# A change to a kernel

A Trainium2 kernel in raw Bass. Each change is traced through the code before it is run; then its result is given, and at the end why.

## The inputs

From the reference program:

~~~python
D_MODEL = 1024
BATCH = 1
SEQ = 1024
DEPTH = 2
DEC_BATCH = 8
DEC_SEQ = 8
PAST_LEN = 256
PAGE_SIZE = 128
N_HEADS_A = 8
HEAD_DIM = 64
WIDTH_A = N_HEADS_A * HEAD_DIM
N_GROUPS_B = 8
GROUP_DIM = 64
WIDTH_B = N_GROUPS_B * GROUP_DIM
CHUNK = 128
Q_BLOCK = 128
EPS = 1e-6
IN_COLS = 4 * WIDTH_A + N_HEADS_A + 3 * WIDTH_B + 2 * D_MODEL
kernel_name = "fox_gmlp_gated_hybrid_step"
_drawn_inputs = setup_inputs
def setup_inputs(seed: int = 0) -> dict:
    key = jax.random.key(seed)
    ks = jax.random.split(key, 20)
    n_pages = PAST_LEN // PAGE_SIZE
    n_used = DEC_BATCH * n_pages
    n_pool = n_used + n_used // 4
    f32 = jnp.float32
    nrm = lambda k, shape, s: jax.random.normal(k, shape, f32) * s
    page_table = jax.random.permutation(ks[0], n_pool)[:n_used].reshape(DEC_BATCH, n_pages).astype(jnp.int32)
    return {
        "x_prompt": nrm(ks[1], (BATCH, SEQ, D_MODEL), 1.0),
        "x_sample": nrm(ks[2], (DEC_BATCH, DEC_SEQ, D_MODEL), 1.0),
        "cache_k": nrm(ks[3], (DEPTH, n_pool, PAGE_SIZE, N_HEADS_A, HEAD_DIM), 1.0),
        "cache_v": nrm(ks[4], (DEPTH, n_pool, PAGE_SIZE, N_HEADS_A, HEAD_DIM), 1.0),
        "cache_logf": jax.nn.log_sigmoid(3.0 + nrm(ks[5], (DEPTH, n_pool, PAGE_SIZE, N_HEADS_A), 1.0)),
        "page_table": page_table,
        "norm_g": 1.0 + nrm(ks[6], (DEPTH, D_MODEL), 0.05),
        "w_in": nrm(ks[7], (DEPTH, D_MODEL, IN_COLS), D_MODEL ** -0.5),
        "b_forget": 3.0 + nrm(ks[8], (DEPTH, N_HEADS_A), 0.5),
        "q_norm_g": 1.0 + nrm(ks[9], (DEPTH, HEAD_DIM), 0.05),
        "k_norm_g": 1.0 + nrm(ks[10], (DEPTH, HEAD_DIM), 0.05),
        "v_norm_g": 1.0 + nrm(ks[11], (DEPTH, WIDTH_B), 0.05),
        "w_s": nrm(ks[12], (DEPTH, N_GROUPS_B, CHUNK, CHUNK), CHUNK ** -0.5),
        "b_s": 1.0 + nrm(ks[13], (DEPTH, N_GROUPS_B, CHUNK), 0.1),
        "w_proj_a": nrm(ks[14], (DEPTH, WIDTH_A, D_MODEL), WIDTH_A ** -0.5),
        "w_proj_b": nrm(ks[15], (DEPTH, WIDTH_B, D_MODEL), WIDTH_B ** -0.5),
        "w_out": nrm(ks[16], (DEPTH, D_MODEL, D_MODEL), D_MODEL ** -0.5),
    }
def setup_inputs(seed=0):
    import zlib
    import numpy as np
    out = dict(_drawn_inputs(seed))
    spreads = {}
    factors = {'cache_logf': 3.064, 'q_norm_g': 8.0}
    for name, (base, spread) in spreads.items():
        noise = np.random.default_rng([zlib.crc32(name.encode()), seed]).standard_normal(out[name].shape)
        drawn = base * np.exp(spread * noise) if base else spread * noise
        out[name] = __import__('jax').numpy.asarray(drawn.astype(out[name].dtype))
    for name, factor in factors.items():
        out[name] = (out[name] * factor).astype(out[name].dtype)
    return out
~~~

## The kernel

This version passes the check below. Parts that the changes do not touch are left out, as marked.

~~~python
import concourse.bass as bass
from concourse import mybir
from contextlib import ExitStack
F32 = mybir.dt.float32
F32R = mybir.dt.float32r
I32 = mybir.dt.int32
ALU = mybir.AluOpType
ACT = mybir.ActivationFunctionType
AX = mybir.AxisListType
P = 128
D = 1024
KT = D // P
SEQ, DEPTH, DB, DT, PAST = 1024, 2, 8, 8, 256
NS_TOK = DB * DT
NTOK = SEQ + NS_TOK
H, HD = 8, 64
WA = H * HD
PAIRS = H // 2
NT = SEQ // P + 1
# ... lines 20 to 36 left out
        self.nc, self.tag, self.at = nc, tag, start
# ... lines 38 to 49 left out
        last = nc.tensor.matmul(out, sl, mh, start=False, stop=stop and i == n - 1)
# ... lines 51 to 53 left out
def rows_phase(nc, l, g, project, sem):
    R = Region(nc, "wo" if project else "in", g.free_rows if project else g.free)
    tag = "w" if project else "i"
    S = lambda n: sem(f"{tag}_{n}")
# ... lines 58 to 62 left out
    if project:
        NW, NST = 16, 4
# ... lines 65 to 78 left out
    with nc.Block() as block:
        @block.sync
        def _(sp):
            src = g.gains[0:1, :] if not project else g.gains[bass.ds(l + 1, 1), :]
            sp.dma_start(gain[:, :], src.to_broadcast([P, D])).then_inc(consts, 16)
# ... lines 84 to 113 left out
            sp.wait_ge(y_out[0], 16 * ((NT + 1) // 2))
            sp.wait_ge(y_out[1], 16 * (NT // 2))
# ... lines 116 to 217 left out
        def _(pe):
            def transposes(t):
# ... lines 220 to 222 left out
                for k in range(KT):
# ... lines 224 to 227 left out
            for t in range(NT):
                if project:
# ... lines 230 to 233 left out
                    for half in range(2):
                        for k in range(KT):
                            u = half * KT + k
# ... lines 237 to 241 left out
                            last = three(nc, yps[t % 2][half][0:ROWS[t], :],
                                         [(g.h_hi[:, k, r], g.h_lo[:, k, r], whi[:, u, :], wlo[:, u, :])],
                                         k == 0, k == KT - 1)
# ... lines 245 to 249 left out
            if project:
                transposes(NT - 1)
LAG = 2
FB = 2 * KT
NF = 4
class Filler:
    def __init__(self, plan):
        self.plan = plan
        self.pieces = [(b, c, half) for b in range(FB) for c in range(3) for half in range(2)]
        self.at = 0
# ... lines 260 to 263 left out
    def weights(self, upto):
        while self.split < min(upto, 2 * FB):
            self.plan.append(("G", self.split))
            self.split += 1
    def read(self, left):
        while len(self.unread) > left:
            f = self.unread.pop(0)
            self.plan.append(("E", f))
            self.unsaved.append(f)
    def spill(self, left):
        while len(self.unsaved) > left:
            self.plan.append(("D", self.unsaved.pop(0)))
    def half(self):
        if self.at == len(self.pieces):
            return
        b, c, half = self.pieces[self.at]
        if half == 0:
            self.read(1)
        self.plan.append(("P", b, c, half))
        self.at += 1
        self.open = half == 0
        if half:
            self.spill(0)
# ... lines 287 to 292 stand in the diff
        self.read(0)
    def end(self):
        while self.at < len(self.pieces):
            self.half()
        self.read(0)
        self.spill(0)
def attention_plan():
    plan = [("W", 0, k) for k in range(KT)]
    for t in range(NT):
        plan.append(("Z", 0, t))
        if t:
            plan.append(("X", 0, t - 1))
# ... lines 305 to 315 stand in the diff
    PER = 12
    def put(n, *steps):
        after.setdefault(n, []).extend(steps)
    for h in range(H):
        if h:
            put(PER * (h - 1), ("N", h))
# ... lines 322 to 324 left out
    for p in range(1, PAIRS):
        at = [2, 6, 10, 14, 18] if p == 1 else [3, 5, 7, 9, 11, 13, 15, 17, 19]
        for t, n in zip(range(NT - len(at), NT), at):
            n += 2 * PER * (p - 1)
            put(n, ("Z", p, t))
            if t and ("X", p, t - 1) not in plan:
                put(n, ("X", p, t - 1))
        put(n + 1, ("X", p, NT - 1))
        if p + 1 < PAIRS:
            for k in range(KT):
                put(n + 1 + k // 2, ("W", p + 1, k))
    steps = [(h, G, j) for h in range(H) for G in range(2) for j in range(4 * G + 4)]
    left = sum(2 * (s[0] == "Z") for v in after.values() for s in v) + len(fill.pieces) - fill.at
    total, spent = left, 0
# ... lines 339 to 344 stand in the diff
            if j == 4 * G + 3:
                plan.append(("O", h, G))
        for s in after.pop(n, []):
            if s[0] == "Z":
                fill.before_z()
                spent += 2
            plan.append(s)
        while spent < total * (n + 1) / (len(steps) + 1) and fill.at < len(fill.pieces):
            fill.half()
            spent += 1
    fill.end()
    assert not after
    return plan
def attention_phase(nc, l, g, sem):
    plan = attention_plan()
# ... lines 360 to 370 stand in the diff
    prob = R("prob", [P, NBLK * P])
    pt_hi, pt_lo = R("pthi", [P, LAG + 1, 512], F32R), R("ptlo", [P, LAG + 1, 512], F32R)
    decay = R("decay", [P, SEQ])
# ... lines 374 to 377 left out
    bf, ff = R("bf", [P, H]), R("ff", [P, NT * H])
    f1, f2, f3, f4 = (R(f"f{i}", [P, NT * H]) for i in range(4))
    assert R.at <= g.end, (R.at, g.end)
    zps, sps, tps, ops, xps = g.bank[0:2], g.bank[2:4], g.bank[4:6], g.bank[6], g.bank[7]
    ncum = prob[0:H, 0:SEQ]
    ones = prob[0:H, SEQ:2 * SEQ]
# ... lines 384 to 392 left out
    for s in plan:
        if s[0] == "X":
# ... lines 395 to 397 left out
    for s in plan:
        if s[0] == "Z":
            n += s[2] < PT_
            vlo_before[s] = n
# ... lines 402 to 408 stand in the diff
    f_ready, f_abs, f_exp, f_u, f_ln, f_done, f_out = S("f"), S("fabs"), S("fexp"), S("fu"), S("fln"), S("fd"), S("fo")
    c_ps, c_done, c_out, n_in = S("cps"), S("cd"), S("co"), S("nin")
    s_ready, s_taken, e_bias, e_done, p_ready = S("s"), S("st"), S("eb"), S("ed"), S("p")
    t_ready, t_hi, t_lo, v_done, o_done = S("t"), S("thi"), S("tlo"), S("v"), S("od")
    dve_own, pool_own = S("dve"), S("pool")
    units, loads = {}, []
    pool_lo, dve_lo = [], []
    for s in plan:
        if s[0] in ("W", "G"):
            units[s] = len(loads)
            loads.append(s)
            (dve_lo if s[0] == "W" and s[2] % 2 else pool_lo).append(s)
    lo_at = {s: i + 1 for of in (pool_lo, dve_lo) for i, s in enumerate(of)}
    bank_of, bank_before, users = {}, {}, []
    for s in plan:
        if s[0] == "Z" or s[0] == "P" and s[3] == 0:
# ... lines 425 to 427 left out
            users.append(s)
    def blk(i):
        return i * (i + 1) // 2 * P
    def before(kind, pair):
        heads = 2 * (pair + 1)
        return {"S": lambda: sum((i + 4) // 4 for i in range(PT_)) * heads,
                "V": lambda: 12 * heads}[kind]()
# ... lines 435 to 437 left out
    def wait_bank(eng, s):
        if s in bank_before:
            u = bank_before[s]
            if u[0] == "Z":
                eng.wait_ge(z_free, order[u] + 1)
            else:
                eng.wait_ge(p_taken, 3 * u[1] + u[2] + 1)
    def bank(s):
        return zps[bank_of[s]]
    with nc.Block() as block:
        @block.sync
        def _(sp):
            def load_w(u):
                if u >= NST:
                    wait_split(sp, loads[u - NST])
                slot = u % NST
                if loads[u][0] == "W":
                    p, k = loads[u][1:]
                    src = g.w_in[bass.ds(l, 1), k * P:(k + 1) * P, :].rearrange("a p n -> (a p) n")
                    sp.dma_start(stage[:, slot, 0:3 * P].rearrange("p (s n) -> p s n", s=3),
                                 src[:, 0:3 * WA].rearrange("p (s n) -> p s n", s=3)[:, :, p * P:(p + 1) * P])\
                      .then_inc(w_in[slot], 16)
                    sp.dma_start(stage[:, slot, 3 * P:WID], src[:, C_F:C_F + H]).then_inc(w_in[slot], 16)
                else:
                    b, half = divmod(loads[u][1], 2)
                    src = w_cols(g, l, 4 * half, (C_MA, C_MB)[b % 2] + b // 2 * P)
                    sp.dma_start(stage[:, slot, 0:2 * P].rearrange("p (k n) -> p k n", k=2),
                                 src[:, 0:2, :]).then_inc(w_in[slot], 16)
                    sp.dma_start(stage[:, slot, 2 * P:512].rearrange("p (k n) -> p k n", k=2),
                                 src[:, 2:4, :]).then_inc(w_in[slot], 16)
            for u in range(NST):
                load_w(u)
# ... lines 470 to 475 left out
            for s in plan:
                if s[0] in ("W", "G"):
                    if units[s] + NST < len(loads):
                        load_w(units[s] + NST)
                elif s[0] == "D":
# ... lines 481 to 487 stand in the diff
                    q = slice(HD * (h % 2), HD * (h % 2) + HD)
                    sp.wait_ge(o_done, oi + 1)
                    sp.dma_start(g.a_dram[q, h // 2, 512 * G:512 * G + 512], ao[q, oi % 2, :]).then_inc(a_out[oi % 2], 16)
                elif s[0] == "Z":
# ... lines 492 to 505 left out
                elif s[0] == "F":
# ... lines 507 to 511 left out
                elif s[0] == "C":
# ... lines 513 to 515 left out
                elif s[0] == "N":
                    h = s[1]
                    if h:
                        sp.wait_ge(s_taken, before("S", 0) // 2 * h)
                    sp.dma_start(decay[:, :], g.ncum_dram[h:h + 1, :].to_broadcast([P, SEQ])).then_inc(n_in, 16)
            last = count["Z"]
# ... lines 522 to 529 stand in the diff
            for s in plan:
                kind = s[0]
                if s == ("Z", 0, 0):
                    act.wait_ge(consts, 80)
                    nc.scalar.activation(gqk[:, 0:P], gqk[:, 0:P], ACT.Copy, scale=HD ** -0.5).then_inc(gq_r, 1)
                if kind == "W":
# ... lines 536 to 538 left out
                    if p and k < KT - 1:
                        act.wait_ge(w_used, (KT - 1) * (p - 1) + k + 1)
                    elif p:
                        act.wait_ge(z_ready, NT * p)
                    nc.scalar.activation(whi[:, k, :], stage[:, u % NST, 0:WID], ACT.Copy).then_inc(w_hi, 1)
                elif kind == "G":
                    u, fu = units[s], s[1]
                    act.wait_ge(w_in[u % NST], 32 * (u // NST + 1))
                    if fu >= NF:
                        b, half = divmod(fu - NF, 2)
                        act.wait_ge(p_full if half else p_used, 3 * b + 3 if half else b + 1)
                    nc.scalar.activation(fhi[:, fu % NF, :], stage[:, u % NST, :], ACT.Copy).then_inc(w_hi, 1)
                elif kind == "E":
                    f = s[1]
# ... lines 553 to 561 stand in the diff
                    zi, n = order[s], ROWS[t]
                    act.wait_ge(z_ready, zi + 1)
                    if zi >= 2:
                        act.wait_ge(kv_out[zi % 2], 32 * (zi // 2))
                        act.wait_ge(z_free, zi - 1)
                    nc.scalar.activation(zc[0:n, zi % 2, :], bank(s)[0:n, 0:3 * P], ACT.Copy).then_inc(z_copied, 1)
                    if t < PT_:
                        if p >= 2:
                            act.wait_ge(v_done, before("V", p - 2))
                        nc.scalar.activation(v_hi[:, p % 2, t, :], bank(s)[:, 2 * P:3 * P], ACT.Copy).then_inc(vhi_r, 1)
                    else:
                        nc.scalar.activation(g.v_s[:, p * P:(p + 1) * P], bank(s)[0:n, 2 * P:3 * P],
                                             ACT.Copy).then_inc(vhi_r, 1)
                elif kind == "X":
# ... lines 576 to 585 left out
                elif kind == "F":
# ... lines 587 to 608 left out
                elif kind == "O":
# ... lines 610 to 612 left out
                    act.wait_ge(v_done, order[("V", h, G, 4 * G + 3)] + 1)
                    if oi >= 2:
                        act.wait_ge(a_out[oi % 2], 16 * (oi // 2))
                    nc.scalar.activation(ao[q, oi % 2, :], ops[q, :], ACT.Copy).then_inc(o_done, 1)
        @block.gpsimd
        def _(pool):
# ... lines 619 to 624 left out
            for s in plan:
                if s == ("Z", 0, 0):
# ... lines 627 to 638 left out
                elif s[0] == "Z":
# ... lines 640 to 647 left out
                    if zi >= 2:
                        pool.wait_ge(kv_out[zi % 2], 32 * (zi // 2))
                        pool.wait_ge(x_ready, min(zi - 1, count["X"]))
# ... lines 651 to 667 left out
        def _(dve):
# ... lines 669 to 675 left out
            for n, s in enumerate(plan):
# ... lines 677 to 715 left out
                elif kind == "F":
                    dve.wait_ge(f_ready, NT)
# ... lines 718 to 773 left out
        def _(pe):
            for s in plan:
# ... lines 776 to 791 left out
                elif kind == "P":
# ... lines 793 to 805 left out
                    if half:
                        last.then_inc(p_full, 1)
                    elif c == 2:
                        last.then_inc(p_used, 1)
# ... lines 810 to 827 left out
                elif kind == "S":
# ... lines 829 to 832 left out
                    pe.wait_ge(x_lo, xlo_before[("X", h // 2, i)])
# ... lines 834 to 860 left out
                elif kind == "V":
# ... lines 862 to 866 left out
                    pe.wait_ge(vlo_r, vlo_before[("Z", h // 2, j)])
# ... lines 868 to 878 left out
def spatial_phase(nc, l, g, sem):
    R = Region(nc, "sg", g.free_gate)
    S = lambda n: sem(f"s_{n}")
    NST = 4
# ... lines 883 to 903 left out
    with nc.Block() as block:
        @block.sync
        def _(sp):
# ... lines 907 to 922 left out
            for t in range(NT):
                if t == NT - 1:
                    sp.wait_ge(vb_r, NT)
# ... lines 926 to 929 left out
            sp.wait_ge(out, 16 * (NT + 1))
        @block.scalar
        def _(act):
# ... lines 933 to 937 left out
            for t in range(NT):
# ... lines 939 to 955 left out
                nc.scalar.activation(thv[0:n, :], sqv[0:n, :], ACT.Tanh, scale=GC * GS).then_inc(th_r, 1)
# ... lines 957 to 967 left out
        def _(pool):
# ... lines 969 to 976 left out
            for u in range(0, KT, 2):
                pool.wait_ge(w_hi, u + 1)
                split_units(nc, nc.gpsimd, u, stage, whi, wlo, NST, KT).then_inc(w_lo, 1)
# ... lines 980 to 982 left out
            pool.wait_ge(cst2, 16 * DB)
# ... lines 984 to 992 left out
        def _(dve):
# ... lines 994 to 1011 left out
            for u in range(1, KT, 2):
                dve.wait_ge(w_hi, u + 1)
                split_units(nc, nc.vector, u, stage, whi, wlo, NST, KT).then_inc(w_lo_v, 1)
# ... lines 1015 to 1040 left out
            gating(NT - 1)
            dve.wait_ge(g_r, NT)
        @block.tensor
        def _(pe):
# ... lines 1045 to 1053 left out
            def gating(t):
                if t >= 2:
                    pe.wait_ge(g_r, t - 1)
                if t < PT_:
# ... lines 1058 to 1061 left out
                    for p in range(PAIRS):
# ... lines 1063 to 1066 left out
                else:
                    pe.wait_ge(vb_r, NT)
                    for p in range(PAIRS):
# ... lines 1070 to 1072 left out
            for t in range(NT):
# ... lines 1074 to 1077 left out
                for k in range(KT):
                    if t == 0:
                        wait_split(pe, k)
                    last = three(nc, zps[t % 2][0:n, :],
                                 [(g.h_hi[:, k, r], g.h_lo[:, k, r], whi[:, k, :], wlo[:, k, :])], k == 0, k == KT - 1)
                last.then_inc(z_ready, 1)
                if t == 1:
                    spatial_weights()
                elif t:
# ... lines 1087 to 1092 stand in the diff
    plan = [("W", u) for u in range(4)]
    halves = [(i, half) for i in range(len(pieces)) for half in range(2)]
    def half():
        i, part = halves.pop(0)
        plan.append(("P", i, part))
        if part:
            plan.append(("E", i))
            if i and pieces[i - 1][0] != "U":
# ... lines 1101 to 1122 stand in the diff
    plan.append(("H", len(pieces) - 1))
    return pieces, plan
def branches_phase(nc, l, g, sem):
    R = Region(nc, "br", g.free_gate)
    S = lambda n: sem(f"g_{n}")
    pieces, plan = branches_plan()
    NW, NST = 4, 3
    stage, whi, wlo = R("stage", [P, NST, 512]), R("whi", [P, NW, 512], F32R), R("wlo", [P, NW, 512], F32R)
# ... lines 1131 to 1137 stand in the diff
    qbd = R("qbd", [P, PAIRS, DB, 64])
# ... lines 1139 to 1145 stand in the diff
    zps, kps, qps, pps, vps = g.bank[0:3], g.bank[3:5], g.bank[5], g.bank[6], g.bank[7]
    dps = vps
    columns = {"U": C_U, "B": C_GB, "A": C_GA}
    NU = 2 * len(pieces) // 3
# ... lines 1150 to 1154 left out
    pt_in, l_in, k_in, v_in = S("pt"), S("lp"), [S(f"k{i}") for i in range(NK)], [S(f"v{i}") for i in range(NV)]
    cst, zq, qbd_r, d_ps, d_done = S("cst"), S("zq"), S("qbd"), S("dps"), S("dd")
    z_ready, sq_r, w3_r, th_r, g2_r, e_out, s_used, c_hi, c_lo = (S(x) for x in (
        "z", "sq", "w3", "th", "g2", "eo", "su", "chi", "clo"))
    k_ps, kT_r, q_ps, b_r, e_r, p_r, r_ps, pT_r, v_ps, o_r = (S(x) for x in (
# ... lines 1160 to 1163 left out
    def hi_lo(i):
        x, j, c = pieces[i]
        at, n = CHUNKS[c]
        hi, lo = (g.b_hi, g.b_lo) if x == "B" else (g.a_hi, g.a_lo)
        return hi[:, j, at:at + n], lo[:, j, at:at + n], cb[:, cbn[i] % 2, 0:n]
    with nc.Block() as block:
        @block.sync
        def _(sp):
# ... lines 1172 to 1174 left out
            def load_w(u):
                if u >= NST:
                    wait_split(sp, u - NST)
                x, j, c = pieces[3 * (u // 2)]
                sp.dma_start(stage[:, u % NST, :].rearrange("p (k n) -> p k n", k=4),
                             w_cols(g, l, 4 * (u % 2), columns[x] + j * P)).then_inc(w_in[u % NST], 16)
            def load_s(m):
                j, c = divmod(m, 3)
                at, n = CHUNKS[c]
                if m >= 2:
                    sp.wait_ge(s_used, m - 1)
                sp.dma_start(sc[:, m % 2, 0:n], g.s_dram[:, j, at:at + n]).then_inc(s_in[m % 2], 16)
            def load_a(m):
                j, c = divmod(m, 3)
                at, n = CHUNKS[c]
                n = min(n, SEQ - at)
# ... lines 1191 to 1197 stand in the diff
                                 g.cache_k[bass.ds(l, 1), bass.ds(page(b, i), 1), :, :]
                                 .rearrange("a c p n -> (a c p) n")).then_inc(k_in[b % NK], 16)
            def load_v(b):
                if b >= NV:
                    sp.wait_ge(v_ps, b - NV + 1)
                for i in range(NPG):
                    sp.dma_start(vpg[:, b % NV, i, :],
                                 g.cache_v[bass.ds(l, 1), bass.ds(page(b, i), 1), :, :]
# ... lines 1206 to 1235 stand in the diff
                        load_s(m)
                elif s[0] == "H":
                    x, m = pieces[s[1]][0], nth[pieces[s[1]]]
                    if x == "B" and m >= 3 * PAIRS - 2:
                        load_a(m - 3 * PAIRS + 2)
                    elif x == "A" and m + 2 < 3 * PAIRS:
                        load_a(m + 2)
        @block.gpsimd
        def _(pool):
# ... lines 1245 to 1249 left out
            def constants():
                link(nc.gpsimd.memset(ones, 1.0))
                link(nc.gpsimd.affine_select(out=above, in_=ones, compare_op=ALU.is_gt, fill=0.0, base=0,
                                             pattern=[[-1, P]], channel_multiplier=1))
                link(nc.gpsimd.memset(nub, -1.0))
                link(nc.gpsimd.affine_select(out=nub, in_=nub, compare_op=ALU.is_ge, fill=0.0, base=0,
                                             pattern=[[1, 64]], channel_multiplier=-1))
                link(nc.gpsimd.affine_select(out=nub.rearrange("p (b t) -> p b t", t=DT),
                                             in_=nub.rearrange("p (b t) -> p b t", t=DT),
                                             compare_op=ALU.is_ge, fill=0.0, base=0,
                                             pattern=[[-DT, DB], [0, DT]], channel_multiplier=1))
                link(nc.gpsimd.affine_select(out=selh[:, :].rearrange("p (q h) -> p q h", h=H),
                                             in_=ones[0:H, 0:64].rearrange("p (q h) -> p q h", h=H),
                                             compare_op=ALU.is_equal, fill=0.0, base=0,
                                             pattern=[[0, DT], [-1, H]], channel_multiplier=1))
                pool.wait_ge(fills, 2)
                link(nc.gpsimd.affine_select(out=selb[:, :, :].rearrange("p b (q h) -> p b q h", h=H),
                                             in_=selb[:, :, :].rearrange("p b (q h) -> p b q h", h=H),
                                             compare_op=ALU.is_equal, fill=0.0, base=0,
                                             pattern=[[-H, DB], [0, DT], [-1, H]], channel_multiplier=1))
                sm4 = smask[:, :, :].rearrange("p b (c t) -> p b c t", t=DT)
                link(nc.gpsimd.affine_select(out=sm4, in_=sm4, compare_op=ALU.is_equal, fill=NEG, base=0,
                                             pattern=[[-1, DB], [1, DB], [0, DT]], channel_multiplier=0))
                link(nc.gpsimd.affine_select(out=sm4, in_=sm4, compare_op=ALU.is_ge, fill=NEG, base=0,
                                             pattern=[[0, DB], [0, DB], [-H, DT]], channel_multiplier=1))
                pool.sem_inc(zq, 1)
            for s in plan:
                if s[0] == "W":
                    u = s[1]
                    if u % 2 == 0:
                        pool.wait_ge(w_hi, u + 1)
                        split_units(nc, nc.gpsimd, u, stage, whi, wlo, NST, NW).then_inc(w_lo_p, 1)
# ... lines 1282 to 1287 left out
            pool.wait_ge(c_lo, 6 * PAIRS)
        @block.scalar
        def _(act):
            for s in plan:
                if s[0] == "W":
                    u = s[1]
                    act.wait_ge(w_in[u % NST], 16 * (u // NST + 1))
                    if u >= NW:
                        blk, half = divmod(u - NW, 2)
# ... lines 1297 to 1300 left out
                    nc.scalar.activation(whi[:, u % NW, :], stage[:, u % NST, :], ACT.Copy).then_inc(w_hi, 1)
                elif s[0] == "D":
                    act.wait_ge(fills, 3)
                    for p in range(PAIRS):
# ... lines 1305 to 1309 left out
                elif s[0] == "E":
# ... lines 1311 to 1315 left out
                    if x == "U":
# ... lines 1317 to 1323 left out
                        nc.scalar.activation(th[:, 0:n], sq[:, 0:n], ACT.Tanh, scale=GC * GS).then_inc(th_r, 1)
                    else:
                        act.wait_ge(e_out, i)
                        nc.scalar.activation(th[:, 0:n], z, ACT.Tanh, scale=0.5).then_inc(th_r, 1)
# ... lines 1328 to 1348 left out
        def _(dve):
# ... lines 1350 to 1354 left out
            for s in plan:
                if s[0] == "W":
                    u = s[1]
                    if u % 2:
                        dve.wait_ge(w_hi, u + 1)
                        split_units(nc, nc.vector, u, stage, whi, wlo, NST, NW).then_inc(w_lo_v, 1)
# ... lines 1361 to 1364 left out
                elif s[0] == "D":
                    dve.wait_ge(d_ps, 1)
                    nc.vector.tensor_copy(later[:, :], dps[0:64, 0:PAST])
                    nc.vector.tensor_copy(newc[:, :], dps[0:H, PAST:PAST + 64]).then_inc(d_done, 1)
                elif s[0] == "E":
# ... lines 1370 to 1377 left out
                    nc.vector.scalar_tensor_tensor(th[:, 0:n], th[:, 0:n], 1.0, z, ALU.add, ALU.mult).then_inc(g2_r, 1)
                    dve.wait_ge(g2_r, i + 1)
                    if x == "U":
# ... lines 1381 to 1384 left out
                        nc.vector.scalar_tensor_tensor(us[:, at:at + n], th[:, 0:n], 0.25, sc[:, m % 2, 0:n],
# ... lines 1386 to 1388 left out
                    elif x == "B":
# ... lines 1390 to 1392 left out
                        nc.vector.tensor_tensor(cb[:, cbn[i] % 2, 0:n], th[:, 0:n], us[:, at:at + n], ALU.mult).then_inc(e_out, 1)
                    else:
                        m = nth[pieces[i]]
                        dve.wait_ge(a_in[m % 2], 16 * (m // 2 + 1))
                        out = cb[:, m % 2, :]
                        if c == 2:
                            dve.wait_ge(o_r, DB)
                            nc.vector.scalar_tensor_tensor(out[:, SEQ - at:n], g.a_s[:, j, :], 0.5, th[:, SEQ - at:n],
                                                           ALU.mult, ALU.mult)
                        k = min(n, SEQ - at)
                        nc.vector.scalar_tensor_tensor(out[:, 0:k], out[:, 0:k], 0.5, th[:, 0:k],
                                                       ALU.mult, ALU.mult).then_inc(e_out, 1)
                elif s[0] == "Q":
# ... lines 1406 to 1409 left out
                    nc.vector.tensor_reduce(nmx[:, :], qps[0:64, 0:PAST + 64], axis=AX.X, op=ALU.max,
# ... lines 1411 to 1414 left out
                elif s[0] == "R":
                    b = s[1]
                    dve.wait_ge(r_ps, b + 1)
                    if b:
# ... lines 1419 to 1425 stand in the diff
                        r = slice(HD * hh, HD * hh + HD)
                        last = nc.vector.tensor_copy(
                            g.a_s[r, :, DT * b:DT * b + DT],
                            vps[r, 0:PAIRS * 16].rearrange("p (c q h) -> p c q h", c=PAIRS, h=2)[:, :, :, hh])
                    last.then_inc(o_r, 1)
        @block.tensor
        def _(pe):
            for s in plan:
                if s[0] == "D":
                    pe.wait_ge(zq, 1)
                    pe.wait_ge(l_in, 16 * DB * NPG)
                    nc.tensor.matmul(dps[0:64, 0:P], lp[:, 0, :], above, start=True, stop=False)
                    nc.tensor.matmul(dps[0:64, 0:P], lp[:, 1, :], ones, start=False, stop=True)
                    nc.tensor.matmul(dps[0:64, P:2 * P], lp[:, 1, :], above, start=True, stop=True)
                    nc.tensor.matmul(dps[0:H, PAST:PAST + 64], g.logf[0:NS_TOK, PT_, :], nub,
                                     start=True, stop=True).then_inc(d_ps, 1)
                elif s[0] == "P":
# ... lines 1443 to 1450 left out
                    for k in range(4):
                        kk = slice(k * P, (k + 1) * P)
                        last = three(nc, zps[i % 3][:, 0:n],
                                     [(whi[:, u % NW, kk], wlo[:, u % NW, kk],
# ... lines 1455 to 1460 left out
                elif s[0] == "K":
                    b = s[1]
                    pe.wait_ge(k_in[b % NK], 16 * NPG * (b // NK + 1))
                    if b:
                        pe.wait_ge(kT_r, b)
                    for i in range(NPG):
                        for p in range(PAIRS):
                            last = nc.tensor.transpose(kps[i][:, p * P:(p + 1) * P],
                                                       kpg[:, b % NK, i, p * P:(p + 1) * P], g.ident[:, :])
                    last.then_inc(k_ps, 1)
                elif s[0] == "Q":
                    b = s[1]
                    pe.wait_ge(kT_r, b + 1)
                    if b == 0:
                        pe.wait_ge(qbd_r, 2 * PAIRS)
# ... lines 1476 to 1478 left out
                    for p in range(PAIRS):
                        nc.tensor.matmul(qps[0:64, 0:PAST], qbd[:, p, b, :], kT[:, b % 2, p, :], start=p == 0, stop=False)
                    nc.tensor.matmul(qps[0:64, 0:PAST], selb[:, b, :], later[:, :], start=False, stop=True)
                    for p in range(PAIRS):
# ... lines 1483 to 1487 left out
                elif s[0] == "R":
# ... lines 1489 to 1491 left out
                        pe.wait_ge(pT_r, b)
                    for i in range(NPG):
                        nc.tensor.transpose(pps[:, i * 64:(i + 1) * 64], prob[:, i * P:(i + 1) * P], g.ident[0:64, 0:64])
# ... lines 1495 to 1506 stand in the diff
                            nc.tensor.matmul(out, vpg[:, b % NV, i, p * P:(p + 1) * P], rhs(slice(0, P), i),
# ... lines 1508 to 1514 stand in the diff
    NW, NST, NG = 6, 3, 4
    stage, whi, wlo = R("stage", [P, NST, 512]), R("whi", [P, NW, 512], F32R), R("wlo", [P, NW, 512], F32R)
    assert R.at <= g.end, (R.at, g.end)
    gate = Region(nc, "mg", g.h_at)("gate", [P, NG, 2, NTOK])
    PER = 2
    NU = KT * PER
    steps = [(j, c) for j in range(KT) for c in range(3)]
# ... lines 1522 to 1525 left out
    with nc.Block() as block:
        @block.sync
        def _(sp):
            def gates(j):
                if j >= NG:
                    sp.wait_ge(m_b, 3 * (j - NG + 1))
                for x in range(2):
                    sp.dma_start(gate[:, j % NG, x, :], g.gates[2 * j + x, :, :]).then_inc(g_in[j % NG], 16)
            for u in range(NU):
# ... lines 1535 to 1540 left out
                if x and j < NG:
                    gates(j)
            for j in range(NG, KT):
                gates(j)
        @block.scalar
        def _(act):
            for u in range(NU):
                act.wait_ge(w_in[u % NST], 16 * (u // NST + 1))
                if u >= NW:
                    j, x = divmod(u - NW, PER)
                    act.wait_ge(p_ready, 6 * j + 5 + x)
                nc.scalar.activation(whi[:, u % NW, :], stage[:, u % NST, :], ACT.Copy).then_inc(w_hi, 1)
        @block.gpsimd
        def _(pool):
            for u in range(0, NU, 2):
                pool.wait_ge(w_hi, u + 1)
                split_units(nc, nc.gpsimd, u, stage, whi, wlo, NST, NW).then_inc(w_lo_p, 1)
        @block.vector
        def _(dve):
            def lo(u):
                if u < NU:
                    dve.wait_ge(w_hi, u + 1)
                    split_units(nc, nc.vector, u, stage, whi, wlo, NST, NW).then_inc(w_lo_v, 1)
            for u in range(1, NW, 2):
                lo(u)
            for i, (j, c) in enumerate(steps):
# ... lines 1567 to 1573 left out
                nc.vector.scalar_tensor_tensor(m, ta, 1.0, g.bank[b][:, 0:n], ALU.add, ALU.mult).then_inc(m_a, 1)
                dve.wait_ge(p_ready, 2 * i + 2)
                nc.vector.scalar_tensor_tensor(tb, tb, 1.0, g.bank[b + 1][:, 0:n],
# ... lines 1577 to 1625 left out
def program(nc, x_prompt, x_sample, cache_k, cache_v, cache_logf, page_table, norm_g, w_in, b_forget, q_norm_g,
# ... lines 1627 to 1647 left out
    g.gates = nc.dram_tensor("gates", (FB, P, NTOK), F32, kind="Internal").ap()
# ... lines 1649 to 1652 left out
    with ctx:
        def phase(build, *args):
            with ExitStack() as own:
                sems = []
                def sem(name):
                    sems.append(own.enter_context(nc.semaphore(name)))
# ... lines 1659 to 1672 left out
        K = Region(nc, "keep", (nc.sbuf_base + 31) // 32 * 32)
# ... lines 1674 to 1694 left out
        g.bank = [ctx.enter_context(nc.psum_tensor(f"bank{i}", [P, 512], F32)) for i in range(8)]
# ... lines 1696 to 1711 left out
def kernel(**inputs):
# ... lines 1713 to 1717 left out
    for name in _INS:
        a = np.ascontiguousarray(inputs[name])
        arrays[f"in_{name}"] = a
        args.append(nc.dram_tensor(f"in_{name}", a.shape, mybir.dt.from_np(a.dtype), kind="ExternalInput").ap())
    for i, shape in enumerate(_OUTS):
        args.append(nc.dram_tensor(f"out_{i}", shape, F32, kind="ExternalOutput").ap())
# ... lines 1724 to 1726 left out
~~~

## The check

Each version is built for the chip and then run in the instruction-level simulator with its race detector on. The run must end, and the outputs must be finite and agree with the reference within bounds. A version can fail by a data race, a semaphore race, a deadlock, NaN or inf, wrong values, a read of memory that it has not written, or a refusal by the build. The simulator fills memory that was never written with NaN and refuses most reads of bytes that still belong to an earlier tile. The race detector takes semaphore waits and drains, with what follows from them, as order. Queue order serves between TensorE's matmuls and transposes, except in the row-tile case below; on another engine it does not order a compute instruction's write after an earlier compute instruction's read, whatever the distance. It also counts as data races, when nothing orders them, two engines on one PSUM bank and 32-partition quadrant, reads included; two matmuls from different row tiles of one tiling mode into one bank and quadrant; and two Pool instructions in which different Q7 cores both read or both write the same 16 partitions, the cores being counted from each operand's start partition. A wait on an engine's compute instruction covers its earlier compute instructions. Most reads of SBUF or PSUM bytes last written under another tensor's name are refused, padding included.

## Change 1, to the kernel above

~~~diff
--- before.py
+++ after.py
@@ -287,6 +287,9 @@
             self.unread.append(3 * b + c)
             if c == 2:
                 self.weights(2 * b + 2 + NF)
+    def chunk(self):
+        self.half()
+        self.half()
     def before_z(self):
         if self.open:
             self.half()
@@ -305,11 +308,22 @@
     plan += [("W", 1, k) for k in range(KT)]
     fill = Filler(plan)
     fill.weights(NF)
-    plan += [("X", 0, NT - 1), ("F",), ("Z", 1, 0), ("Z", 1, 1), ("X", 1, 0), ("C",), ("N", 0),
-             ("Z", 1, 2), ("X", 1, 1), ("Z", 1, 3), ("X", 1, 2)]
+    plan += [("X", 0, NT - 1), ("F",), ("Z", 1, 0), ("Z", 1, 1)]
+    fill.chunk()
+    plan += [("X", 1, 0), ("C",), ("N", 0)]
+    fill.before_z()
+    plan += [("Z", 1, 2), ("X", 1, 1)]
+    fill.chunk()
+    fill.before_z()
+    plan += [("Z", 1, 3), ("X", 1, 2)]
+    fill.chunk()
+    fill.read(0)
+    plan += [("S", 0, 0), ("S", 0, 1), ("X", 1, 3)]
     fill.half()
+    plan += [("S", 0, 2)]
     fill.half()
-    plan += [("S", 0, i) for i in range(4)] + [("X", 1, 3)]
+    fill.read(0)
+    plan += [("S", 0, 3)]
     fill.half()
     fill.half()
     after = {}
@@ -339,6 +353,7 @@
     for n in range(len(steps) + LAG):
         if n < len(steps):
             plan.append(("T",) + steps[n])
+        fill.read(0)
         if n >= LAG:
             plan.append(("V",) + steps[n - LAG])
             h, G, j = steps[n - LAG]
@@ -360,11 +375,11 @@
     R = Region(nc, "at", g.free_attention)
     S = lambda n: sem(f"a_{n}")
     WID = 3 * P + H
-    NW, NST = KT, 4
+    NW, NST, NTH = KT, 4, 3
     stage = R("stage", [P, NST, 512])
     whi, wlo = R("whi", [P, NW, WID], F32R), R("wlo", [P, NW, WID], F32R)
     fhi, flo = R("fhi", [P, NF, 512], F32R), R("flo", [P, NF, 512], F32R)
-    th, ao = R("th", [P, 2, 384]), R("ao", [P, 2, 512])
+    th, ao = R("th", [P, NTH, 384]), R("ao", [P, 2, 512])
     qk_hi, qk_lo = R("qkhi", [P, 2, 2, SEQ], F32R), R("qklo", [P, 2, 2, SEQ], F32R)
     v_hi, v_lo = R("vhi", [P, 2, PT_, P], F32R), R("vlo", [P, 2, PT_, P], F32R)
     NBLK = PT_ * (PT_ + 1) // 2
@@ -402,7 +417,7 @@
     consts, gq_r = S("consts"), S("gq")
     w_in = [S(f"win{i}") for i in range(NST)]
     w_hi, w_lo_p, w_lo_v, w_used = S("whi"), S("wlop"), S("wlov"), S("wused")
-    p_full, p_taken, p_used, th_out, a_out = S("pf"), S("pt"), S("pu"), [S("th0"), S("th1")], [S("ao0"), S("ao1")]
+    p_full, p_taken, p_used, th_out, a_out = S("pf"), S("pt"), S("pu"), [S(f"th{i}") for i in range(NTH)], [S("ao0"), S("ao1")]
     z_ready, z_copied, vhi_r, vlo_r, z_free, qn_r = S("z"), S("zc"), S("vhi"), S("vlo"), S("zfree"), S("qn")
     ms_r, kv_out = S("ms"), [S("kv0"), S("kv1")]
     x_ready, x_hi, x_lo = S("x"), S("xhi"), S("xlo")
@@ -481,7 +496,7 @@
                     b, c = divmod(s[1], 3)
                     at, n = CHUNKS[c]
                     sp.wait_ge(p_taken, s[1] + 1)
-                    sp.dma_start(g.gates[b, :, at:at + n], th[:, s[1] % 2, 0:n]).then_inc(th_out[s[1] % 2], 16)
+                    sp.dma_start(g.gates[b, :, at:at + n], th[:, s[1] % NTH, 0:n]).then_inc(th_out[s[1] % NTH], 16)
                 elif s[0] == "O":
                     h, G = s[1:]
                     oi = order[s]
@@ -522,8 +537,9 @@
             sp.wait_ge(kv_out[0], 32 * ((last + 1) // 2))
             sp.wait_ge(kv_out[1], 32 * (last // 2))
             sp.wait_ge(f_out, 32)
+            for i in range(NTH):
+                sp.wait_ge(th_out[i], 16 * (3 * FB // NTH))
             for i in range(2):
-                sp.wait_ge(th_out[i], 16 * (3 * FB // 2))
                 sp.wait_ge(a_out[i], 16 * H)
         @block.scalar
         def _(act):
@@ -553,9 +569,9 @@
                     b, c = divmod(f, 3)
                     n = CHUNKS[c][1]
                     act.wait_ge(p_full, f + 1)
-                    if f >= 2:
-                        act.wait_ge(th_out[f % 2], 16 * (f // 2))
-                    nc.scalar.activation(th[:, f % 2, 0:n], bank(("P", b, c, 0))[:, 0:n], ACT.Tanh,
+                    if f >= NTH:
+                        act.wait_ge(th_out[f % NTH], 16 * (f // NTH))
+                    nc.scalar.activation(th[:, f % NTH, 0:n], bank(("P", b, c, 0))[:, 0:n], ACT.Tanh,
                                          scale=0.5).then_inc(p_taken, 1)
                 elif kind == "Z":
                     p, t = s[1:]
@@ -1087,6 +1103,7 @@
                     gating(t - 2)
             gating(NT - 2)
             gating(NT - 1)
+NK, NV = 3, 2
 def branches_plan():
     pieces = [(x, j, c) for j in range(PAIRS) for x in "UB" for c in range(3)]
     pieces += [("A", j, c) for j in range(PAIRS) for c in range(3)]
@@ -1101,22 +1118,28 @@
                 plan.append(("H", i - 1))
         if i % 3 == 2 and 2 * (i // 3 + 2) + part < 2 * len(pieces) // 3:
             plan.append(("W", 2 * (i // 3 + 2) + part))
-    half()
-    half()
+    for loads in ([("LK", 0)], [("LK", 1)], [("LV", 0)], [("D",), ("LV", 1), ("LK", 2)]):
+        half()
+        half()
+        plan.extend(loads)
     for slot in range(DB + 3):
         if slot < DB:
             plan.append(("K", slot))
-        if slot == 0:
-            plan.append(("D",))
+            if slot + NK < DB:
+                plan.append(("LK", slot + NK))
         half()
         if 0 <= slot - 1 < DB:
             plan.append(("Q", slot - 1))
         half()
         if 0 <= slot - 3 < DB:
-            plan.append(("V", slot - 3))
+            plan.append(("V", slot - 3, 0))
         half()
         if 0 <= slot - 2 < DB:
             plan.append(("R", slot - 2))
+        if 0 <= slot - 3 < DB:
+            plan.append(("V", slot - 3, 1))
+            if slot - 3 + NV < DB:
+                plan.append(("LV", slot - 3 + NV))
         half()
     while halves:
         half()
@@ -1131,7 +1154,6 @@
     sq, th = R("sq", [P, 384]), R("th", [P, 384])
     us = R("us", [P, NTOK])
     sc, cb = R("sc", [P, 2, 384]), R("cb", [P, 2, 384])
-    NK, NV = 3, 2
     kpg, vpg = R("k", [P, NK, NPG, WA]), R("v", [P, NV, NPG, WA])
     kT = R("kT", [P, 2, PAIRS, PAST])
     prob, probT = R("prob", [64, PAST + 64]), R("probT", [P, 3, 64])
@@ -1139,7 +1161,7 @@
     lp = R("lp", [P, NPG, DB * H])
     later = R("later", [64, PAST])
     newc = R("newc", [H, 64])
-    above, ones, nub = cb[:, 0, 0:P], cb[:, 0, P:2 * P], cb[0:64, 0, 2 * P:2 * P + 64]
+    above, ones, nub = (kpg[:, NK - 1, 0, 0:P], kpg[:, NK - 1, 0, P:2 * P], kpg[0:64, NK - 1, 0, 2 * P:2 * P + 64])
     selb, selh, smask = R("selb", [64, DB, 64]), R("selh", [H, 64]), R("smask", [64, DB, 64])
     nmx, sm, rc = R("nmx", [64, 1]), R("sm", [64, 1]), R("rc", [64, 1])
     assert R.at <= g.b_at, (R.at, g.b_at)
@@ -1191,7 +1213,9 @@
                 sp.wait_ge(c_lo, 3 * PAIRS + m - 1)
                 sp.dma_start(cb[:, m % 2, 0:n], g.a_dram[:, j, at:at + n]).then_inc(a_in[m % 2], 16)
             def load_k(b):
-                if b >= NK:
+                if b == NK - 1:
+                    sp.wait_ge(d_ps, 1)
+                elif b >= NK:
                     sp.wait_ge(k_ps, b - NK + 1)
                 for i in range(NPG):
                     sp.dma_start(kpg[:, b % NK, i, :],
@@ -1206,30 +1230,24 @@
                                  .rearrange("a c p n -> (a c p) n")).then_inc(v_in[b % NV], 16)
             for u in range(NST):
                 load_w(u)
-            load_s(0)
-            load_s(1)
             sp.wait_ge(pt_in, 16)
-            load_k(0)
             for b in range(DB):
                 for i in range(NPG):
                     v = page(b, i)
                     sp.dma_start(lp[:, i, b * H:(b + 1) * H],
                                  g.cache_logf[bass.ds(l, 1), bass.ds(v, 1), :, :]
                                  .rearrange("a c p n -> (a c p) n")).then_inc(l_in, 16)
-            for b in range(1, NK):
-                load_k(b)
-            for b in range(NV):
-                load_v(b)
+            load_w(NST)
+            load_s(0)
+            load_s(1)
             for s in plan:
                 if s[0] == "W":
-                    if s[1] + NST < NU:
+                    if s[1] and s[1] + NST < NU:
                         load_w(s[1] + NST)
-                elif s[0] == "K":
-                    if s[1] + NK < DB:
-                        load_k(s[1] + NK)
-                elif s[0] == "V":
-                    if s[1] + NV < DB:
-                        load_v(s[1] + NV)
+                elif s[0] == "LK":
+                    load_k(s[1])
+                elif s[0] == "LV":
+                    load_v(s[1])
                 elif s[0] == "E" and pieces[s[1]][0] == "U":
                     m = nth[pieces[s[1]]] + 2
                     if m < 3 * PAIRS:
@@ -1419,7 +1437,7 @@
                         dve.wait_ge(v_ps, b)
                     nc.vector.tensor_copy(probT[:, 0:2, :], pps[:, 0:2 * 64].rearrange("p (g r) -> p g r", g=2))
                     nc.vector.tensor_copy(probT[0:64, 2, :], pps[0:64, 2 * 64:3 * 64]).then_inc(pT_r, 1)
-                elif s[0] == "V":
+                elif s[0] == "V" and s[2]:
                     b = s[1]
                     dve.wait_ge(v_ps, b + 1)
                     for hh in range(2):
@@ -1495,12 +1513,12 @@
                     nc.tensor.transpose(pps[0:64, 2 * 64:3 * 64], prob[:, PAST:PAST + 64],
                                         g.ident[0:64, 0:64]).then_inc(r_ps, 1)
                 elif s[0] == "V":
-                    b = s[1]
+                    b, part = s[1:]
                     pe.wait_ge(v_in[b % NV], 16 * NPG * (b // NV + 1))
                     pe.wait_ge(pT_r, b + 1)
                     if b:
                         pe.wait_ge(o_r, b)
-                    for p in range(PAIRS):
+                    for p in (2 * part, 2 * part + 1):
                         out = vps[:, p * 16:(p + 1) * 16]
                         rhs = lambda rows, i: probT[rows, i, :].rearrange("p (q h) -> p q h", h=H)[:, :, 2 * p:2 * p + 2]
                         for i in range(NPG):
@@ -1508,7 +1526,8 @@
                                              start=i == 0, stop=False)
                         last = nc.tensor.matmul(out, g.v_s[:, p * P:(p + 1) * P], rhs(slice(0, 64), 2),
                                                 start=False, stop=True)
-                    last.then_inc(v_ps, 1)
+                    if part:
+                        last.then_inc(v_ps, 1)
 def merge_phase(nc, l, g, sem):
     R = Region(nc, "me", g.free_merge)
     S = lambda n: sem(f"m_{n}")
~~~

### Trace

1. Hunks in order.
- `Filler.chunk` does two `half()` calls.
- The attention prologue moves pieces 0 to 2 among `Z`/`X`/`C`/`N` and interleaves two more pieces with `S`.
- The main loop gains `fill.read(0)` between `T` and `V`.
- `th` goes from 2 to 3 slots, with three `th_out` semaphores, in the `D` DMA, the final waits and `E`.
- In branches, `NK, NV` become module names and `LK`/`LV` steps appear. `D` moves before `K 0`, and `V` is split in two.
- `above`, `ones` and `nub` move from `cb` to `kpg` slot 2. `load_k(2)` waits for `d_ps`.
- The SP prologue is reordered. The DVE and PE `V` handlers follow the split.

2. Attention plan by hand. Users of the two `zps` banks run Z(1,0), Z(1,1), P0, Z(1,2), P1, Z(1,3), P2, P3, P4. Some bank wait might point at a release that comes later in the plan.
- P0 follows Z(1,0).
- `before_z` places E0 before Z(1,2), and P1 needs `p_taken` 1 from that E0.
- E1 precedes Z(1,3), and P2 needs E1.
- P3 needs `z_free` 13 from Z(1,3). P4 needs E2, placed by `fill.read(0)` before S(0,0).
- Later, `fill.read(0)` or `before_z` places E(k) before piece k+2 starts.

Each release precedes its waiter in plan order. The lines that build `bank_before` are left out; this uses the two-bank rotation implied by `zps[bank_of[s]]`.

3. Does moved `X`/`Z` order break the Pool wait `x_ready >= zi - 1`? Z(1,2) is zi = 11 and needs 10, which is nine X of pair 0 plus X(1,0), already in the plan. Z(1,3) needs 11, given by X(1,1). Z(1,4) at n = 2 needs 12, given by X(1,2). X(1,3) now sits between S(0,1) and S(0,2); it writes pair slot 1, while these S read pair 0. The test `("X", p, t - 1) not in plan` prevents a second copy.

4. Weights. Piece 2 ends with `self.weights(6)`, giving G4 and G5. ACT at G4 waits `p_used >= 1`, from P(0,2,0). G5 waits `p_full >= 3`, from P(0,2,1). Both matmul halves are earlier in the plan. SP's load for unit u+4 at step u waits only for the split of u at the same step. `units` and `lo_at` are recomputed from the plan, so the counts follow.

5. `th` ring. E(f) waits `th_out[f % 3] >= 16*(f//3)`. For f = 3 that is 16, from D0. D0 is placed by `spill(0)` after P1's second half. Generally `fill.read(0)` or `before_z` puts E(f-2) in the plan before P(f-1)'s second half, which spills it before E(f), so D(f-3) is certainly earlier.
   D(f) waits `p_taken >= f+1`, so slot data is finished. D(f+3) follows E(f+3), which waited for D(f), so one DMA is in flight per semaphore. The last values are 48/3 = 16 DMAs, i.e. 256 each, matching `16 * (3 * FB // NTH)`.

6. The extra `fill.read(0)` puts E after `T`. ACT then waits for a finished P (`p_full`), which PE issued earlier in plan order. An open half is not in `unread`, so no half-accumulated bank is read. E reads a `zps` bank while S, T and V use banks 2 to 6, and the next user of that bank waits for `p_taken`.

7. Space. `th` grows by 384*4 = 1536 bytes per partition. The total is checked by `assert R.at <= g.end`. The base `g.free_attention`, `g.end` and some tiles are left out, so the total cannot be formed. This stays an unresolved small risk. One more semaphore is one of the 256 on the core, of which some are reserved, and the phase's semaphores are scoped.

8. Constants in `kpg` slot 2. The columns are 0:128, 128:256 and 256:320 of 512, inside one row. Pool's memsets and `affine_select` write them under the name `k` before any read, and PE reads after `zq`.
   Does the page DMA overwrite them early? `load_k(2)` is the slot's first load and does `sp.wait_ge(d_ps, 1)`; `d_ps` is on the last matmul of `D`, which covers the earlier ones. Pool's own reads of `ones` precede `zq`, which PE waited on.
   Slot 2's next load, b = 5, waits `k_ps >= 3`. `cb` no longer holds the constants, so B piece 3 writing `cb` before `D` harms nothing printed.

9. SP order in branches. `load_w(3)` now precedes the plan and waits for split 0. That needs `w_in[0]`, already issued, then ACT and Pool W0. Pool's constants wait only for `fills`; where they are called is left out. The guard `if s[1] and ...` skips W0, so unit 3 is loaded once and W1 loads unit 4.
   At LK 2, SP blocks on `d_ps`. PE's `D` follows P3, whose weights 2 and 3 are issued, and needs `l_in` 256 from the 16 log DMAs issued beforehand. E0 to E2 need `sc` loads 0 to 2, also issued earlier. No cycle.

10. Page rings. K0 uses `k_in[0] >= 32` from LK 0. LK 3 follows K0 and waits `k_ps >= 1`. LK 7 follows K4 and waits 5. LV 2 follows V(0,1) and waits `v_ps >= 1`; LV 7 follows V(5,1) and waits 6. All eight of each are loaded once.

11. Split `V` against `R`. The plan has V(b,0), a half, R(b+1), V(b,1). DVE at R(b+1) waits `v_ps >= b+1`, which now comes from the later V(b,1). Is that a deadlock?
   PE at R(b+1) waits `pT_r >= b+1` from DVE's R(b), transposes into bank 6, then reaches V(b,1). That needs only `pT_r >= b+1`, `v_in`, and `o_r >= b` from DVE's V(b-1,1), all earlier than DVE's R(b+1). PE proceeds, `v_ps` rises, and DVE overwrites `probT` only then.
   For b = 0, R(1) waits `v_ps >= 1`, reached by V(0,1). For b = 7 there is no R(8).

12. Bank 7 under the split. Each p group finishes (`stop=True`) before the next start, so clearing written bits, which by the Trainium skill's PSUM page leaves data intact, loses nothing. DVE reads only after part 1's `v_ps`, and V(b+1,0) waits `o_r >= b+1`. The `s[2]` test makes DVE copy once. ACT and Pool handlers in left-out lines are not judged.

13. A pieces with c = 2 have DVE waiting `o_r >= 8` on itself. Piece 26 ends at half 54, while the slots end at 8 + 44 = 52 halves, so V(7,1) is earlier.

14. Weighing. No fault follows from printed lines. The riskiest new access is the page DMA into `kpg` slot 2 over the constants, closed by `sp.wait_ge(d_ps, 1)`; next is `probT` under split V, closed by DVE's `v_ps` wait. What remains is the unseen space total and the hidden handlers. The forecast is a pass.

Verdict before the run: it passes the check (chance of passing: 84 in 100).

### Result

The version passed the check. It also gave the right result on a Trainium2 chip.

## Why change 1 passed

A near version failed with a data race:

~~~text
RaceCondition: Single-core race (core 0)
WRITE(br_cb_9388) without proper synchronization with prior op READ(br_cb_9388) which is PE instruction #3526, but this WRITE is only synchronized with PE instructions through #3524.
Prior Instruction I-11314 :  PE Matmult out=[dt.float32@bank7_set:[[512, 64], [1, 128]]] in=[dt.float32@br_cb_9388_set+128:[[768, 128], [1, 128]], dt.float32@br_lp_9395_set+64:[[128, 128], [1, 64]]] start_tensor_calc=False stop_tensor_calc=True tile_size=(128, 64) tile_position=(0, 0) 
[cut]
~~~

From that version to this one:

~~~diff
--- before.py
+++ after.py
@@ -1119,5 +1119,5 @@
         if i % 3 == 2 and 2 * (i // 3 + 2) + part < 2 * len(pieces) // 3:
             plan.append(("W", 2 * (i // 3 + 2) + part))
-    for loads in ([("LK", 0)], [("LK", 1)], [("LV", 0)], [("LK", 2), ("LV", 1), ("D",)]):
+    for loads in ([("LK", 0)], [("LK", 1)], [("LV", 0)], [("D",), ("LV", 1), ("LK", 2)]):
         half()
         half()
@@ -1162,5 +1162,5 @@
     later = R("later", [64, PAST])
     newc = R("newc", [H, 64])
-    above, ones, nub = cb[:, 0, 0:P], cb[:, 0, P:2 * P], cb[0:64, 0, 2 * P:2 * P + 64]
+    above, ones, nub = (kpg[:, NK - 1, 0, 0:P], kpg[:, NK - 1, 0, P:2 * P], kpg[0:64, NK - 1, 0, 2 * P:2 * P + 64])
     selb, selh, smask = R("selb", [64, DB, 64]), R("selh", [H, 64]), R("smask", [64, DB, 64])
     nmx, sm, rc = R("nmx", [64, 1]), R("sm", [64, 1]), R("rc", [64, 1])
@@ -1214,5 +1214,7 @@
                 sp.dma_start(cb[:, m % 2, 0:n], g.a_dram[:, j, at:at + n]).then_inc(a_in[m % 2], 16)
             def load_k(b):
-                if b >= NK:
+                if b == NK - 1:
+                    sp.wait_ge(d_ps, 1)
+                elif b >= NK:
                     sp.wait_ge(k_ps, b - NK + 1)
                 for i in range(NPG):
~~~

The place that could most easily break is the moved `("D",)`. It now stands after four pieces, so `("E", 3)`, the first B piece, precedes it. DVE's E3 writes `cb[:, cbn[i] % 2, 0:n]`, and no printed line of it waits for anything from `D`.

The near version still had `above, ones, nub` in `cb[:, 0, ...]`. Its message shows PE reading `br_cb_9388_set+128` against `br_lp_9395_set+64` into bank 7. That is `nc.tensor.matmul(dps[0:64, 0:P], lp[:, 1, :], ones, ...)`. The `cb` write was ordered after PE only through #3524, not #3526. The writer is not named; it is likely DVE's E3.

In the kernel before the change, `D` came after piece 0. DVE's own `dve.wait_ge(d_ps, 1)` therefore stood before E3 in its stream.

Here the constants lie in `kpg[:, NK - 1, 0, ...]`, which E3 never touches. That slot's first page load waits: `if b == NK - 1: sp.wait_ge(d_ps, 1)`. `d_ps` rides on the last matmul of `D`. Dropping that wait alone is not run.

The deciding rule comes from the message and the check: a write needs a wait chain past the earlier read on another engine. The code supplies that chain.

The trace in hindsight. The forecast was right. Step 8 decided it: it saw piece 3 write `cb` before `D`, found the constants gone from `cb`, and closed the page load with `d_ps`. The recount agrees: 16 log DMAs give 256, `k_ps >= 3` guards load 5, and piece 26 ends at half 54 against 52. Steps 2 (`bank_before`), 7 (space total), 9 (where the constants are built) and 12 (hidden handlers) rested partly on left-out lines. The build and run settle the space doubt, and the pass shows no fault for the others in the simulator. The chip gave the right result in its own run.

To carry over. When a step that reads scratch constants is moved later in a shared plan, list every engine's writes to that buffer that now come before it. If the constants move to another buffer, check that its first new writer waits for the last read.
